# A change to a kernel

A Trainium2 kernel in raw Bass. Each change is traced through the code before it is run; then its result is given, and at the end why.

## The inputs

From the reference program:

~~~python
D_MODEL = 2048
BATCH = 1
SEQ = 128
DEPTH = 1
DEC_BATCH = 1
DEC_SEQ = 512
PAST_LEN = 128
GRID_W = 64
MIX_WIDTH = D_MODEL
GLA_WIDTH = MIX_WIDTH // 2
POOL_WIDTH = MIX_WIDTH - GLA_WIDTH
GLA_HEADS = 4
GLA_DV = GLA_WIDTH // GLA_HEADS
GLA_DK = GLA_DV // 2
GLA_KEY_WIDTH = GLA_HEADS * GLA_DK
GLA_GATE_RANK = 16
GLA_GATE_TEMP = 16.0
GLA_CHUNK = 64
POOL_WINDOWS = (2, 4, 8, 16)
POOL_GROUPS = len(POOL_WINDOWS)
POOL_GROUP_DIM = POOL_WIDTH // POOL_GROUPS
D_FF = ((8 * D_MODEL + 2) // 3 + 255) // 256 * 256
ALPHA = (2 * DEPTH) ** 0.25
BETA = (8 * DEPTH) ** -0.25
LN_EPS = 1e-5
Q_OFF = 0
K_OFF = Q_OFF + GLA_KEY_WIDTH
V_OFF = K_OFF + GLA_KEY_WIDTH
G_OFF = V_OFF + GLA_WIDTH
AF_OFF = G_OFF + GLA_WIDTH
AB_OFF = AF_OFF + GLA_GATE_RANK
P_OFF = AB_OFF + GLA_GATE_RANK
IN_WIDTH = P_OFF + POOL_WIDTH
kernel_name = 'hymba_gla_pool_dit_step'
_drawn_inputs = setup_inputs
def setup_inputs(seed: int = 0) -> dict:
    key = jax.random.key(seed)
    ks = jax.random.split(key, 22)
    nrm = lambda k, shape, s: jax.random.normal(k, shape, jnp.float32) * s
    return {
        'x_prompt': nrm(ks[0], (BATCH, SEQ, D_MODEL), 1.0),
        'x_sample': nrm(ks[1], (DEC_BATCH, DEC_SEQ, D_MODEL), 1.0),
        'state_gla': nrm(ks[2], (DEPTH, 2, DEC_BATCH, GLA_HEADS, GLA_DK, GLA_DV), 0.5),
        'c': nrm(ks[3], (DEC_BATCH, D_MODEL), 1.0),
        'c_ctx': nrm(ks[4], (D_MODEL,), 1.0),
        'ln_in_g': 1.0 + nrm(ks[5], (D_MODEL,), 0.05),
        'ln_in_b': nrm(ks[6], (D_MODEL,), 0.02),
        'w_ada': nrm(ks[7], (DEPTH, D_MODEL, 6 * D_MODEL), 0.5 * D_MODEL ** -0.5),
        'b_ada': nrm(ks[8], (DEPTH, 6 * D_MODEL), 0.02),
        'w_in': nrm(ks[9], (DEPTH, D_MODEL, IN_WIDTH), D_MODEL ** -0.5),
        'w_a2': nrm(ks[10], (DEPTH, 2, GLA_GATE_RANK, GLA_KEY_WIDTH), GLA_GATE_RANK ** -0.5),
        'b_a': nrm(ks[11], (DEPTH, 2, GLA_KEY_WIDTH), 0.5),
        'gla_norm_g': 1.0 + nrm(ks[12], (DEPTH, GLA_WIDTH), 0.05),
        'w_pool': nrm(ks[13], (DEPTH, POOL_GROUPS, POOL_GROUP_DIM, POOL_GROUP_DIM), POOL_GROUP_DIM ** -0.5),
        'pool_scale': 1.0 + nrm(ks[14], (DEPTH, POOL_WIDTH), 0.1),
        'w_out': nrm(ks[15], (DEPTH, MIX_WIDTH, D_MODEL), BETA * MIX_WIDTH ** -0.5),
        'ln1_g': 1.0 + nrm(ks[16], (DEPTH, D_MODEL), 0.05),
        'ln1_b': nrm(ks[17], (DEPTH, D_MODEL), 0.02),
        'w_gu': nrm(ks[18], (DEPTH, D_MODEL, 2 * D_FF), D_MODEL ** -0.5),
        'w_down': nrm(ks[19], (DEPTH, D_FF, D_MODEL), BETA * D_FF ** -0.5),
        'ln2_g': 1.0 + nrm(ks[20], (DEPTH, D_MODEL), 0.05),
        'ln2_b': nrm(ks[21], (DEPTH, D_MODEL), 0.02),
    }
def setup_inputs(seed=0):
    import zlib
    import numpy as np
    out = dict(_drawn_inputs(seed))
    spreads = {}
    factors = {'state_gla': 8.0,
     'gla_norm_g': 21.546,
     'pool_scale': 5.799,
     'ln1_b': 2.814,
     'ln2_b': 2.772}
    for name, (base, spread) in spreads.items():
        noise = np.random.default_rng([zlib.crc32(name.encode()), seed]).standard_normal(out[name].shape)
        drawn = base * np.exp(spread * noise) if base else spread * noise
        out[name] = __import__('jax').numpy.asarray(drawn.astype(out[name].dtype))
    for name, factor in factors.items():
        out[name] = (out[name] * factor).astype(out[name].dtype)
    return out
~~~

## The kernel

This version passes the check below. Parts that the changes do not touch are left out, as marked.

~~~python
import numpy as np
import concourse.bass as bass
from concourse import mybir
F32 = mybir.dt.float32
F32R = mybir.dt.float32r
U32 = mybir.dt.uint32
ALU = mybir.AluOpType
ACT = mybir.ActivationFunctionType
P = 128
D = 2048
KT = D // P
N_PROMPT, N_SAMPLE = 128, 512
# ... lines 13 to 34 left out
SC, SH = 0, 1
V_OFF, G_OFF, A_OFF, P_OFF = 1024, 2048, 3072, 3104
K_ARR = 2 * RANK + 1
def unit_plan():
# ... lines 39 to 42 left out
    def gate(h):
        return [("g", h, 0, G_OFF + h * DV), ("g", h, 1, G_OFF + h * DV + P)]
    plan += head(0)
    for h in range(1, HEADS):
        plan += gate(h - 1) + head(h)
    plan += [("p", j // 2, j % 2, P_OFF + j * P) for j in range(8)]
    plan += gate(HEADS - 1)
    return plan
PLAN = unit_plan()
assert len(PLAN) == N_IN
# ... lines 53 to 74 left out
W_U, W_MIX = 0, 10240
W_ROWS = (12800, 10240)
X_FIRST, S_TMP = 10240, 15360
D_RAW = 10240
DG = 4
N_DG = FB // DG
N_DOWN = 5 * N_DG
LAST_A, LAST_B = 3 * N_DG, 4 * N_DG
TAIL = 3
def down_unit(j):
    b, g = divmod(j, N_DG)
    return min(b, 3), g, ((0, TT), (0, TAIL), (TAIL, TT))[max(0, b - 2)]
HK = KT // 2
VER = HK * HALF
QUAD = HK * P
B11, B21, B22, T2, T3, T4, T1, B12 = range(8)
X_SLOT = {B21: 0, B22: 2, T2: 1, T3: 3}
SLOT_AFTER = (B21, T2, B22, T3)
PLAIN = 2
N_PLAIN, ITEMS = 8 * PLAIN, 6 * PLAIN
N_PROD = N_PLAIN + 7 * (FB - PLAIN)
N_ITEM = N_PROD - N_PLAIN + ITEMS
A11, A12, A21, A22, S1 = range(5)
W_OF = (A11, A12, A12, A11, A21, A22, S1)
PLAIN_Q = (A11, A21, A12, A22)
PLAIN_PAIR, PLAIN_HALF = (0, 1, 1, 0), (0, 0, 1, 1)
PLAIN_BANK = ((1, 2), (3, 4), (5, 6), (7, 0))
TURN_V, TURN_S = (0, 6), (7, 3, 7, 5)
def turn_bank_s(a):
    return TURN_S[a % 2 + (0 if a < HK else 2)]
def turned_of(engine, a):
    if a < 4:
        return (a if engine == "v" else 4 + a), 0
    if a < HK:
        return HK + (a - 4 if engine == "v" else a), 0
    return (a - HK if engine == "v" else a), 1
def prod_of(n):
    return PLAIN + (n - N_PLAIN) // 7, (n - N_PLAIN) % 7
LOW = 16384
PRO_ROW, PRO_TMP = 0, 1024
H_SCORE, H_ROW = 0, 2048
H_CARRY = 640
F_A, F_B, F_SIL, F_HF = 0, 640, 960, 1280
G_GATE, G_BIAS, G_LN = 0, 1024, 1536
HIGH = 2560
STEP = 2048
SECTIONS = ((1, SC), (0, SH))
FIRST_STEPS = 32
RING = 2
ADA = [(2, "row", 0), (4, "col", SC), (3, "col", SH), (5, "row", 1)]
X_AFTER = {0: 2, 1: 3, 2: 4}
UNIT_AFTER = {7: 0, 8: 1, 11: 2, 31: 3}
TURN_AFTER = {0: (0,), 1: (1,), 2: (2, 3), 3: (4,)}
FIRST_SLOT = (0, 1, 2, 3, 4, 5, 6, 7, 0, 1, 2, 5, 6, 7, 8, 0, 1, 2, 9, 6, 7, 8, 1, 6, 2, 9, 7, 8, 2, 9, 7, 8)
N_FIRST = 10
EARLY = 3
# ... lines 131 to 137 stand in the diff
        gap = [[], [], [], []]
        steps.append([n, gap])
    def put(n, quarter, *items):
        n, quarter = n + quarter // 4, quarter % 4
        steps[n][1][quarter].extend(items)
# ... lines 143 to 170 stand in the diff
            flat.append(("main", n, quarter))
# ... lines 172 to 181 stand in the diff
        uses = []
        for c in need.get(kind, ""):
            x = "AB".index(c)
            uses.append((x, used[x]))
            used[x] += 1
        out.append((kind, a, b, uses))
    fills.extend(used)
    return out
FILLS = []
SCHEDULE = add_pairs(make_schedule(), FILLS)
USES = {(kind, a, b): uses for kind, a, b, uses in SCHEDULE}
def stage_uses():
    out = []
    for kind, a, b, _ in SCHEDULE:
        if kind == "evac" and PLAN[a][0] in "vg":
            out.append((PLAN[a][0],) + PLAN[a][1:3])
        if kind == "poolmm":
            out += [("y", a, 0), ("y", a, 1)]
    return out
STAGE = stage_uses()
STAGE_AT = {key: i for i, key in enumerate(STAGE)}
def spills_before(i, slot):
    return sum(1 for k in range(i) if k % 2 == slot and STAGE[k][0] != "v")
def chunk_order(d):
    pr, sa = list(range(P_CH)), list(range(P_CH, NCH))
    return (pr, sa) if d == 0 else (pr[::-1], sa[::-1])
def state_slot(d):
    pr, sa = chunk_order(d)
    slots = {pr[1]: 0}
    slots.update({c: 1 + j for j, c in enumerate(sa)})
    return slots
def outer_col(i):
    return (i % 2) * 512 + (i % 4 // 2) * 256
FINAL = 9
def backbone(nc, x_all, state_gla, w_ada, w_in_b, wa2, w_pool_l, w_out, w_gu_b, w_down, consts,
             vecs, rcnt, rows, y_all, new_state):
    xn_d = nc.dram_tensor("normed_scratch", (TT, P, D), F32, kind="Internal").ap()
    hid_d = nc.dram_tensor("hidden_scratch", (FB, P, T), F32, kind="Internal").ap()
    mix_d = nc.dram_tensor("mixed_scratch", (KT, P, T), F32, kind="Internal").ap()
    gs_d = nc.dram_tensor("silu_g_scratch", (8, P, T), F32, kind="Internal").ap()
    mod_d = nc.dram_tensor("gates_scratch", (2, 2, D), F32, kind="Internal").ap()
    x_t = x_all.rearrange("(t p) d -> t p d", p=P)
    y_t = y_all.rearrange("(t p) d -> t p d", p=P)
    w_ada_v = w_ada.rearrange("(m k p) (g q c) -> g q m p k c", p=P, k=4, g=6, q=4)
    w_out_v = w_out.rearrange("(kg k p) (nb c) -> nb kg p k c", kg=4, k=4, p=P, nb=4)
    w_down_v = w_down.rearrange("(g k p) (nb c) -> nb g p k c", g=N_DG, k=DG, p=P, nb=4)
    perm = nc.alloc_sbuf_tensor("perm", [P, N_PERM], F32)
    with nc.sbuf_tensor("x_raw", [P, 2 * KT * T], F32) as x_raw:
        pass
    x_hi = nc.alloc_sbuf_tensor("x_hi", [P, KT, T], F32R)
    x_lo = nc.alloc_sbuf_tensor("x_lo", [P, KT, T], F32R)
    raw_w = nc.alloc_sbuf_tensor("raw_w", [P, 2, UNIT], F32)
    w_hi = nc.alloc_sbuf_tensor("w_hi", [P, 2, UNIT], F32R)
    w_lo = nc.alloc_sbuf_tensor("w_lo", [P, 2, UNIT], F32R)
    with nc.sbuf_tensor("low", [P, LOW], F32) as low:
        pass
# ... lines 238 to 328 left out
        at = F_HF + T * (b % 2) + HALF * half
# ... lines 330 to 374 left out
    state_in = sem("state_in")
    scanned = sem("scanned")
    final_state = sem("final_state")
    state_out = sem("state_out")
# ... lines 379 to 452 left out
        at = TAIL * P if j >= LAST_B else 0
# ... lines 454 to 456 left out
    def hid_raw(j):
        slot = lo(D_RAW + DG * T * (j % 2), DG * T).rearrange("p (k c) -> p k c", k=DG)
        return slot[:, :, hid_cols(j)[1]]
# ... lines 460 to 463 left out
    def scan_index(h, d):
        return 2 * h + d
# ... lines 466 to 470 left out
    def _(sp):
# ... lines 472 to 490 left out
        def load_ada(i):
# ... lines 492 to 496 left out
            sp.dma_start(ring_slot(i), w_ada_v[ADA[a // 4][0], a % 4, i % 4]).then_inc(ada_in[i % RING], 16)
# ... lines 498 to 510 left out
        for kind, a, b, uses in SCHEDULE:
            g = scan_index(a, b)
            if kind == "main" and b == 2 and a < 2:
                continue
# ... lines 515 to 518 left out
            elif kind == "ada":
                i = 4 * a + b
                if i + RING < ADA_STEPS:
                    load_ada(i + RING)
            elif kind == "row_store":
                x, k = USES["adasum", a, 0][0]
                sp.wait_ge(drained[x], k + 1)
                sp.dma_start(mod_d[ADA[a // 4][2], :, (a % 4) * 512:(a % 4) * 512 + 512],
                             high[0:2, H_ROW:H_ROW + 512]).then_inc(row_out, 16)
            elif kind == "wa":
                if a:
                    x, k = USES["gate", a - 1, 1][0]
# ... lines 531 to 533 left out
            elif kind == "state":
                if g:
                    for x, k in USES["mix", (g - 1) // 2, (g - 1) % 2]:
                        sp.wait_ge(filled[x], k + 1)
                sp.dma_start(lo(L_ST + 256, 256), state_gla[b, a]).then_inc(state_in, 16)
            elif kind == "final":
                sp.wait_ge(final_state, g + 1)
                sp.dma_start(new_state[b, a], lo(L_ST + FINAL * 256, 256)).then_inc(state_out, 16)
# ... lines 542 to 545 left out
            elif kind == "main" and b == 3 and PLAN[a][0] == "p" and PLAN[a][2] == 0:
                g = PLAN[a][1]
                if g:
                    for x, k in USES["poolmm", g - 1, 0]:
                        sp.wait_ge(filled[x], k + 1)
                else:
                    sp.wait_ge(ada_used, ADA_STEPS)
# ... lines 553 to 580 left out
        for x, k in USES["poolmm", 3, 0]:
# ... lines 582 to 584 left out
        for i in range(2, N_OUT):
# ... lines 586 to 588 left out
            if i == 3:
# ... lines 590 to 594 left out
                sp.wait_ge(state_out, 16 * 2 * HEADS)
# ... lines 596 to 699 left out
    def _(pool):
# ... lines 701 to 707 left out
        pool.wait_ge(ada_used, ADA_STEPS)
# ... lines 709 to 730 left out
    def _(act):
# ... lines 732 to 797 left out
            return ap[:, half * HALF:(half + 1) * HALF]
        def stage_slot(i):
            return lo(L_STAGE + (i % 2) * T, T)
        def stage_free(i):
            if i < 2:
                return
            key = STAGE[i - 2]
            if key[0] == "v":
                x, k = USES[("vT",) + key[1:]][0]
                act.wait_ge(filled[x], k + 1)
            else:
                act.wait_ge(spilled[i % 2], 16 * spills_before(i - 1, i % 2))
        def evac(n):
            kind, h, j, _ = PLAN[n]
            act.wait_ge(unit_used, n + 1)
            if n == 0:
                act.wait_ge(h_split, KT)
            if kind == "a":
                for half in range(2):
                    ins = nc.scalar.activation(half_of(low[0:2 * RANK, L_AT:L_AT + T], half),
                                               ps[0:2 * RANK, main_bank(n, half), 0:HALF], ACT.Copy)
                ins.then_inc(zin_evac, 1)
            elif kind in "qk":
                if h:
                    act.wait_ge(qe_done, 2 * h)
                    act.wait_ge(ke_done, 2 * h)
                dst = lo(L_Q if kind == "q" else L_K, T)
                for half in range(2):
                    ins = nc.scalar.activation(half_of(dst, half), zin(n, half), ACT.Copy,
                                               scale=DK ** -0.5 if kind == "q" else 1.0)
                ins.then_inc(zin_evac, 1)
            elif kind == "v":
                i = STAGE_AT["v", h, j]
                stage_free(i)
                for half in range(2):
                    ins = nc.scalar.activation(half_of(stage_slot(i), half), zin(n, half), ACT.Copy)
                ins.then_inc(zin_evac, 1)
            elif kind == "g":
                i = STAGE_AT["g", h, j]
                stage_free(i)
                for half in range(2):
                    ins = nc.scalar.activation(half_of(stage_slot(i), half), zin(n, half), ACT.Silu)
                ins.then_inc(zin_evac, 1)
                act.wait_ge(zin_evac, n + 1)
                act.dma_start(gs_d[2 * h + j], stage_slot(i)).then_inc(spilled[i % 2], 16)
            else:
                act.wait_ge(pads_zero, 1)
                jj = 2 * h + j
                if jj:
                    act.wait_ge(pooled, jj)
                grid = lo(L_PA + PPR, ROWS * PROW).rearrange("p (r c) -> p r c", r=ROWS)
                first = (HALF - N_PROMPT) // GRID_W
                nc.scalar.activation(lo(L_PA + PAD, N_PROMPT), zin(n, 0)[:, 0:N_PROMPT], ACT.Copy)
                nc.scalar.activation(grid[:, 0:first, PAD:PAD + GRID_W],
                                     zin(n, 0)[:, N_PROMPT:HALF].rearrange("p (r c) -> p r c", c=GRID_W),
                                     ACT.Copy)
                nc.scalar.activation(grid[:, first:ROWS, PAD:PAD + GRID_W],
# ... lines 855 to 861 stand in the diff
                    split_in(a + 3 if a < 2 else a + 2)
            elif kind == "vT":
                x, k = uses[0]
                if a and b == 0:
                    for xx, kk in USES["mix", a - 1, 1]:
                        act.wait_ge(filled[xx], kk + 1)
                act.wait_ge(filled[x], k + 1)
                nc.scalar.activation(tiles(lo(L_V, TT * DV), DV)[:, :, b * P:(b + 1) * P],
                                     tiles(pair(x)), ACT.Copy).then_inc(drained[x], 1)
            elif kind == "gate":
                x, k = uses[0]
                e = lo(L_E, T)
                act.wait_ge(gate_split, g + 1)
                nc.scalar.activation(e, pair(x), ACT.Abs).then_inc(drained[x], 1)
                act.wait_ge(drained[x], k + 1)
                link(nc.scalar.activation(e, e, ACT.Exp, scale=-1.0))
                nc.scalar.activation(e, e, ACT.Ln, bias=1.0).then_inc(softplus, 1)
            elif kind == "cum":
                act.wait_ge(bdiff, g + 1)
                nc.scalar.activation(cols(C_DEC, NCH), cols(C_BL, NCH), ACT.Exp, scale=GATE_SCALE)
                nc.scalar.activation(lo(L_E, T), lo(L_LA, T), ACT.Exp, scale=GATE_SCALE).then_inc(expb, 1)
                nc.scalar.activation(lo(L_E3, T), lo(L_E3, T), ACT.Exp, scale=GATE_SCALE).then_inc(expd, 1)
                act.wait_ge(qe_done, g + 1)
                nc.scalar.activation(lo(L_E, T), lo(L_LA, T), ACT.Exp, scale=-GATE_SCALE).then_inc(expn, 1)
            elif kind == "score":
                x, k = uses[1]
                act.wait_ge(filled[x], k + 1)
                act.wait_ge(expn, g + 1)
                nc.scalar.activation(lo(L_LA, T), pair(x), ACT.Copy).then_inc(drained[x], 1)
            elif kind == "square":
                for x, k in USES["mix", a, 1]:
                    act.wait_ge(drained[x], k + 1)
                nc.scalar.activation(lo(L_E, 2 * T), lo(L_O, 2 * T), ACT.Square).then_inc(squared, 1)
            elif kind == "norm":
                x, k = uses[0]
                act.wait_ge(filled[x], k + 1)
                nc.scalar.activation(lo(L_LA, T), pair(x), ACT.Ln, scale=1.0 / DV,
                                     bias=cols(C_EPS, 1)).then_inc(drained[x], 1)
                act.wait_ge(drained[x], k + 1)
                nc.scalar.activation(lo(L_LA, T), lo(L_LA, T), ACT.Exp, scale=-0.5).then_inc(rms_done, 1)
            elif kind == "poolmm":
                for blk, (x, k) in enumerate(uses):
                    i = STAGE_AT["y", a, blk]
                    stage_free(i)
                    act.wait_ge(filled[x], k + 1)
                    nc.scalar.activation(stage_slot(i), pair(x), ACT.Copy,
                                         scale=vec(V_PSC + 2 * a + blk, 1)).then_inc(drained[x], 1)
                    act.wait_ge(drained[x], k + 1)
                    act.dma_start(mix_d[8 + 2 * a + blk], stage_slot(i)).then_inc(spilled[i % 2], 16)
            elif kind == "adarow":
                act.wait_ge(ada_used, 4 * a + 4)
                rows_out = sum(1 for i in range(a) if ADA[i // 4][1] == "row")
                if a and ADA[(a - 1) // 4][1] == "row":
                    act.wait_ge(row_out, 16 * rows_out)
                elif a:
                    xx, kk = USES["adacol", a - 1, 0][0]
                    act.wait_ge(filled[xx], kk + 1)
                nc.scalar.activation(high[:, H_ROW:H_ROW + 512], ps[:, 3, :], ACT.Copy).then_inc(ada_row, 1)
            elif kind == "adasum":
                x, k = uses[0]
# ... lines 922 to 1085 left out
    def _(dve):
# ... lines 1087 to 1104 left out
        def affine(t, tile, gain, shift, done, n):
            dve.wait_ge(normed, n)
            link(nc.vector.tensor_tensor(tile, tile, gain, ALU.mult))
            nc.vector.tensor_tensor(tile, tile, shift, ALU.add).then_inc(done, 1)
# ... lines 1109 to 1118 left out
        def add_bias(i, q, dst, src, done):
            bias = b_ada_col[:, i, 4 * q:4 * q + 4].unsqueeze(2).to_broadcast([P, 4, 2])
            nc.vector.tensor_tensor(dst, src, bias, ALU.add).then_inc(done, 1)
# ... lines 1122 to 1134 left out
        def split_tile(src, k, done):
            link(nc.vector.tensor_copy(x_hi[:, k, :], src))
            nc.vector.tensor_tensor(x_lo[:, k, :], src, x_hi[:, k, :].bitcast(F32),
                                    ALU.subtract).then_inc(done, 1)
# ... lines 1139 to 1148 left out
                add_bias(section, q, mod_col[:, section, 4 * q:4 * q + 4, :],
                         ps[:, 6 + g, 0:8].rearrange("p (k c) -> p k c", c=2), mod_cols)
            dve.wait_ge(mod_cols, 2 * q + 2)
            fold_norm(V_LNIN, 4 * q, 4)
            if q == 0:
                split_rest(0)
            for k in range(4 * q, 4 * q + 4):
                dve.wait_ge(h_tmp, k + 1)
                split_tile(high[:, PRO_TMP + (k % 2) * T:PRO_TMP + (k % 2) * T + T], k, h_split)
            if q == 0:
                split_rest(1)
        def pool_tile(grp, j):
            w = WINDOWS[grp]
            jj = 2 * grp + j
            out = lo(L_POOLED + j * T, T)
            rc = lo(L_RC, T)
            pa, pb, pc = L_PA, L_PB, L_PC
            if jj >= 2:
                for x, k in USES["poolmm", grp - 1, 0]:
                    dve.wait_ge(filled[x], k + 1)
            if j == 0:
                dve.wait_ge(pool_in, 32 * (grp + 1))
            src, n, s, dst = lo(pa, PPR), PPR, 1, pb
            while s < w:
                n -= s
                link(nc.vector.tensor_tensor(lo(dst, n), src[:, 0:n], src[:, s:s + n], ALU.add))
                src, dst, s = lo(dst, n), (pc if dst == pb else pb), 2 * s
            at = PAD - w // 2
            link(nc.vector.tensor_tensor(out[:, 0:N_PROMPT], src[:, at:at + N_PROMPT],
                                         rc[:, 0:N_PROMPT], ALU.mult))
            nc.vector.tensor_tensor(out[:, 0:N_PROMPT], out[:, 0:N_PROMPT], lo(pa + PAD, N_PROMPT),
                                    ALU.subtract)
            grid = lo(pa + PPR, ROWS * PROW).rearrange("p (r c) -> p r c", r=ROWS)
            src, n, s, dst = grid, PROW, 1, pb
            while s < w:
                n -= s
                nxt = lo(dst, ROWS * PROW).rearrange("p (r c) -> p r c", r=ROWS)
                link(nc.vector.tensor_tensor(nxt[:, :, 0:n], src[:, :, 0:n], src[:, :, s:s + n], ALU.add))
                src, dst, s = nxt, (pc if dst == pb else pb), 2 * s
            run = lo(dst, ROWS * GRID_W).rearrange("p (r c) -> p r c", r=ROWS)
            link(nc.vector.tensor_copy(run[:, 0, :], src[:, 0, at:at + GRID_W]))
            for r in range(1, ROWS):
                link(nc.vector.tensor_tensor(run[:, r, :], run[:, r - 1, :], src[:, r, at:at + GRID_W],
                                             ALU.add))
            o2 = out[:, N_PROMPT:T].rearrange("p (r c) -> p r c", r=ROWS)
            up = min(w // 2 - 1, ROWS - 1)
            if up:
                nc.vector.tensor_copy(o2[:, ROWS - up:ROWS, :],
                                      run[:, ROWS - 1:ROWS, :].to_broadcast([P, up, GRID_W]))
            link(nc.vector.tensor_copy(o2[:, 0:ROWS - up, :], run[:, up:ROWS, :]))
            off = w // 2 + 1
            if off < ROWS:
                link(nc.vector.tensor_tensor(o2[:, off:ROWS, :], o2[:, off:ROWS, :],
                                             run[:, 0:ROWS - off, :], ALU.subtract))
            link(nc.vector.tensor_tensor(out[:, N_PROMPT:T], out[:, N_PROMPT:T], rc[:, N_PROMPT:T],
                                         ALU.mult))
# ... lines 1205 to 1211 stand in the diff
                x, k = uses[0]
                grp = a // 4
                slot = ADA[grp][2]
                dve.wait_ge(filled[x], k + 1)
                q = a % 4
                add_bias(2 + slot, q, mod_col[:, slot, 4 * q:4 * q + 4, :],
                         pair(x, 8).rearrange("p (k c) -> p k c", c=2), drained[x])
            elif kind == "gate":
                x, k = uses[0]
                dve.wait_ge(filled[x], k + 1)
                if heads_normed:
                    dve.wait_ge(o_normed, 2 * heads_normed)
                nc.vector.tensor_scalar(lo(L_LA, T), pair(x), 0.0, None, ALU.min).then_inc(gate_split, 1)
                dve.wait_ge(gate_split, g + 1)
                dve.wait_ge(softplus, g + 1)
                nc.vector.tensor_tensor(lo(L_LA, T), lo(L_LA, T), lo(L_E, T),
                                        ALU.subtract).then_inc(la_ready, 1)
                dve.wait_ge(la_ready, g + 1)
                dve.wait_ge(carry_set, 2)
                for half in range(2):
                    la = scan_order(lo(L_LA + HALF * half, HALF), b)
                    ins = nc.vector.tensor_tensor_scan(la, carry, la, 0.0, ALU.mult, ALU.add)
                ins.then_inc(summed, 1)
            elif kind == "cum":
                dve.wait_ge(summed, g + 1)
                at = CHUNK - 1 if b == 0 else 0
                bt = tiles(lo(L_LA, T), CHUNK)
                link(nc.vector.tensor_copy(cols(C_BL, NCH).unsqueeze(2), bt[:, :, at:at + 1]))
                nc.vector.tensor_tensor(tiles(lo(L_E3, T), CHUNK),
                                        cols(C_BL, NCH).unsqueeze(2).to_broadcast([P, NCH, CHUNK]),
                                        bt, ALU.subtract).then_inc(bdiff, 1)
                dve.wait_ge(expb, g + 1)
                nc.vector.tensor_tensor(lo(L_QE, T), lo(L_Q, T), lo(L_E, T), ALU.mult).then_inc(qe_done, 1)
                dve.wait_ge(expd, g + 1)
                nc.vector.tensor_tensor(lo(L_E3, T), lo(L_K, T), lo(L_E3, T), ALU.mult).then_inc(kd_done, 1)
                dve.wait_ge(expn, g + 1)
                nc.vector.tensor_tensor(lo(L_KE, T), lo(L_K, T), lo(L_E, T), ALU.mult).then_inc(ke_done, 1)
            elif kind == "score":
                (xa, ka), (xb, kb) = uses
                dve.wait_ge(filled[xa], ka + 1)
                dve.wait_ge(filled[xb], kb + 1)
                masked = lo(L_E3, T) if b else high[:, H_SCORE:H_SCORE + T]
                link(nc.vector.memset(masked, 0.0))
                mask = tri(b).bitcast(U32).unsqueeze(1).to_broadcast([P, TT, P])
                nc.vector.copy_predicated(tiles(masked), mask, tiles(pair(xa))).then_inc(drained[xa], 1)
                if b:
# ... lines 1258 to 1273 stand in the diff
                    up = pair(x, 1024)[:, at:at + 256]
                    decay = cols(C_DEC + c, 1)
                    if i == 0:
                        ins = nc.vector.tensor_copy(st(0), up)
                    elif i == 1:
                        ins = nc.vector.scalar_tensor_tensor(st(FINAL), st(0), decay, up, ALU.mult, ALU.add)
                    else:
                        ins = nc.vector.scalar_tensor_tensor(st(i), st(i - 1), decay, up, ALU.mult, ALU.add)
                    if i == 1:
                        ins.then_inc(final_state, 1)
                    elif i % 4 == 3 or i == len(order) - 1:
                        ins.then_inc(drained[x], 1)
                        dve.wait_ge(drained[x], k + 1)
                    else:
                        link(ins)
            elif kind == "mix":
                for dv, (x, k) in enumerate(uses):
                    o = lo(L_O + dv * T, T)
                    dve.wait_ge(filled[x], k + 1)
                    if b == 0:
                        if a:
                            dve.wait_ge(o_out, 16 * a)
                        nc.vector.tensor_copy(o[:, CHUNK:T], pair(x)[:, CHUNK:T]).then_inc(drained[x], 1)
                    else:
                        xx, kk = USES["mix", a, 0][dv]
                        dve.wait_ge(drained[xx], kk + 1)
                        nc.vector.tensor_copy(o[:, 0:CHUNK], pair(x)[:, 0:CHUNK])
                        nc.vector.tensor_tensor(o[:, CHUNK:T], o[:, CHUNK:T], pair(x)[:, CHUNK:T],
                                                ALU.add).then_inc(drained[x], 1)
            elif kind == "norm":
                dve.wait_ge(rms_done, a + 1)
                for dv in range(2):
                    o = lo(L_O + dv * T, T)
                    nc.vector.scalar_tensor_tensor(o, o, vec(V_NORM + 2 * a + dv, 1), lo(L_LA, T),
                                                   ALU.mult, ALU.mult).then_inc(o_normed, 1)
                heads_normed += 1
            elif kind == "pool":
                n = [i for i, p in enumerate(PLAN) if p[:3] == ("p", a, b)][0]
                dve.wait_ge(zin_evac, n + 1)
                pool_tile(a, b)
        n_in = [0, 0]
        for i in range(KT):
            kt = KG_ORDER[i // 4] * 4 + i % 4
            if i == KT - 4:
                dve.wait_ge(unit_used, N_IN)
            elif i % 4 == 0:
                dve.wait_ge(last_part, i // 4 + 1)
            base = W_MIX + (i % 2) * 2 * T
            n_in[i % 2] += 32 if kt < 8 else 16
            dve.wait_ge(mix_in[i % 2], n_in[i % 2])
            if kt < 8:
                link(nc.vector.tensor_tensor(lo(base, T), lo(base, T), lo(base + T, T), ALU.mult))
            split_tile(lo(base, T), kt, mix_split)
            if i in (5, 9, 13):
                split_rest(N_IN + 1 + (i - 5) // 4)
        def prod_rest(n):
# ... lines 1330 to 1333 left out
        xa, ka = USES["adacol", 11, 0][0]
# ... lines 1335 to 1337 left out
        def evac_out(nb, t):
            i = TT * nb + t
            gate = gate_row(nb, 0 if t == 0 else 1)
# ... lines 1341 to 1346 left out
            link(nc.vector.tensor_tensor(acc, acc, gate, ALU.mult))
# ... lines 1348 to 1612 left out
    def _(pe):
# ... lines 1614 to 1625 left out
        def ada_step(bank, tile, m, done):
# ... lines 1627 to 1629 left out
            ins.then_inc(done, 1)
        def main_part(n, b):
            part = KG_ORDER[b] if n == N_IN - 1 else b
            for half in range(2):
                for k in range(4 * part, 4 * part + 4):
                    first, last = b == 0 and k % 4 == 0, b == 3 and k % 4 == 3
                    wh = w_part(0, n)[:, k * P:(k + 1) * P]
                    wl = w_part(1, n)[:, k * P:(k + 1) * P]
                    out = ps[:, main_bank(n, half), 0:HALF]
                    xh = x_hi[:, k, half * HALF:(half + 1) * HALF]
                    xl = x_lo[:, k, half * HALF:(half + 1) * HALF]
                    if n < EARLY and half == 0:
                        pe.wait_ge(h_split, k + 1)
                    if n >= EARLY and first:
                        i = 2 * (n - EARLY) + half
                        pe.wait_ge(zin_evac, 1 if i < 2 else 2 if i == 2 else 4 + (i - 3) // 2)
                    mm(out, wh, xh, start=first, stop=False)
                    mm(out, wh, xl, start=False, stop=False)
                    ins = mm(out, wl, xh, start=False, stop=last)
            if b == 3:
                ins.then_inc(unit_used, 1)
            elif n == N_IN - 1:
                ins.then_inc(last_part, 1)
        def first_cols(i):
            pe.wait_ge(mod_rows, i + 1)
            pe.wait_ge(sums_ready, 1)
            for k in range(4):
                c = PRO_ROW + 512 * (i % 2) + k * P
                ins = mm(ps[:, 6 + i % 2, 2 * k:2 * k + 2], high[:, c:c + P], group_sum,
                         start=True, stop=True)
            ins.then_inc(mod_turned, 1)
        used = [0] * N_FIRST
        for i in range(FIRST_STEPS):
            n = FIRST_SLOT[i]
            used[n] += 1
            q, m = i // 8, i % 4
            pe.wait_ge(first_in[n], 16 * used[n])
            if m == 0 and i >= 8:
                pe.wait_ge(mod_cols, i // 4 - 1)
            ada_step(6 + i // 4 % 2, first_slot(n), m, first_used)
            for t in TURN_AFTER.get(i, ()):
                turn_x(t)
            if i % 8 == 4:
                first_cols(i // 4 - 1)
            elif i % 8 == 7:
                first_cols(i // 4)
            if q and i % 8 in (2, 5, 7):
                u = (2, 5, 7).index(i % 8)
                pe.wait_ge(split_done, u + 1)
                main_part(u, q - 1)
        for u in range(EARLY):
            main_part(u, 3)
        def pair_mm(x, n, c, w, rhs, start, stop, **kw):
            return mm(pair(x, 1024)[:, c:c + n], w, rhs, start=start, stop=stop, **kw)
        def take(x, k):
            if k:
                pe.wait_ge(drained[x], k)
# ... lines 1687 to 1693 stand in the diff
                if a >= EARLY:
                    main_part(a, b)
            elif kind == "ada":
                i = 4 * a + b
                if i == 0:
                    pe.wait_ge(zin_evac, 2)
                elif b == 0:
                    pe.wait_ge(ada_row, a)
                pe.wait_ge(ada_in[i % RING], 16 * (i // RING + 1))
                ada_step(3, ring_slot(i), b, ada_used)
            elif kind == "vT":
                x, k = uses[0]
                n = [i for i, p in enumerate(PLAN) if p[:3] == ("v", a, b)][0]
                pe.wait_ge(zin_evac, n + 1)
                take(x, k)
                src = L_STAGE + (STAGE_AT["v", a, b] % 2) * T
                for t in range(TT):
                    ins = nc.tensor.transpose(pair(x)[:, t * P:(t + 1) * P], lo(src + t * P, P), ident)
                ins.then_inc(filled[x], 1)
            elif kind == "gate":
                x, k = uses[0]
                pe.wait_ge(zin_evac, 1)
                pe.wait_ge(ones_row, 1)
                pe.wait_ge(wa_in, 16 * (a + 1))
                take(x, k)
                for c, n in ((0, 512), (512, T - 512)):
                    ins = pair_mm(x, n, c, low[0:K_ARR, L_WA + b * P:L_WA + (b + 1) * P],
                                  low[0:K_ARR, L_AT + c:L_AT + c + n], True, True)
                ins.then_inc(filled[x], 1)
            elif kind == "score":
                (xa, ka), (xb, kb) = uses
                pe.wait_ge(kd_done, g + 1)
                take(xb, kb)
                for t in range(TT):
                    ins = nc.tensor.transpose(pair(xb)[:, t * P:(t + 1) * P], lo(L_E3 + t * P, P), ident)
                ins.then_inc(filled[xb], 1)
                pe.wait_ge(ke_done, g + 1)
                take(xa, ka)
# ... lines 1732 to 1738 stand in the diff
                    pe.wait_ge(drained[xv], kv + 1)
# ... lines 1740 to 1746 stand in the diff
                    t = c // 2
                    ins = pair_mm(x, 256, outer_col(i), low[r:r + CHUNK, L_LA + t * P:L_LA + (t + 1) * P],
                                  low[r:r + CHUNK, L_V + t * DV:L_V + (t + 1) * DV], True, True)
                    if i % 4 == 3 or i == len(order) - 1:
                        ins.then_inc(filled[x], 1)
            elif kind == "mix":
# ... lines 1753 to 1759 stand in the diff
                    for t in range(TT):
                        inter = [c for c in (2 * t, 2 * t + 1) if c in slots]
                        if b:
                            ins = pair_mm(x, P, t * P, lo(L_V + t * DV + dv * P, P), lo(L_E3 + t * P, P),
                                          True, False, skip_group_check=True)
                        for c in inter:
                            ins = pair_mm(x, CHUNK, c * CHUNK, lo(L_ST + slots[c] * 256 + dv * P, P),
                                          lo(L_QE + c * CHUNK, CHUNK), b == 0, b == 0 or c == inter[-1],
                                          skip_group_check=True)
                    ins.then_inc(filled[x], 1)
            elif kind == "norm":
                x, k = uses[0]
                pe.wait_ge(squared, a + 1)
                take(x, k)
                for c, n in ((0, 512), (512, T - 512)):
                    for dv in range(2):
                        ins = pair_mm(x, n, c, ones, lo(L_E + dv * T + c, n), dv == 0, dv == 1)
                ins.then_inc(filled[x], 1)
            elif kind == "poolmm":
                pe.wait_ge(pooled, 2 * a + 2)
                pe.wait_ge(pool_in, 32 * (a + 1))
                for blk, (x, k) in enumerate(uses):
                    take(x, k)
                    for c, n in ((0, 512), (512, T - 512)):
                        for c2 in range(2):
                            ins = pair_mm(x, n, c, lo(L_WP + c2 * 256 + blk * P, P),
                                          lo(L_POOLED + c2 * T + c, n), c2 == 0, c2 == 1)
                    ins.then_inc(filled[x], 1)
            elif kind == "adasum":
                x, k = uses[0]
                pe.wait_ge(ada_row, a + 1)
                take(x, k)
                mm(pair(x, 512)[0:2, :], group_sum, high[:, H_ROW:H_ROW + 512],
                   start=True, stop=True).then_inc(filled[x], 1)
            elif kind == "adacol":
                x, k = uses[0]
                pe.wait_ge(ada_row, a + 1)
                take(x, k)
                for kk in range(4):
                    ins = mm(pair(x, 8)[:, 2 * kk:2 * kk + 2], high[:, H_ROW + kk * P:H_ROW + (kk + 1) * P],
                             group_sum, start=True, stop=True)
                ins.then_inc(filled[x], 1)
        pe.wait_ge(zin_evac, N_IN)
        for x in range(2):
            pe.wait_ge(drained[x], FILLS[x])
        for nb in range(4):
            for kg in range(4):
                u = N_IN + 4 * nb + kg
                s = (u - 1) % 2
                pe.wait_ge(split_done, u + 1)
                for t in range(TT):
                    i = TT * nb + t
                    if kg == 0 and i >= 7:
                        pe.wait_ge(out_evac, i - 6)
                    for k in range(4):
                        kt = KG_ORDER[kg] * 4 + k
# ... lines 1816 to 1852 left out
        def product(out, w, v, n, first, last):
            for k in range(HK):
# ... lines 1855 to 1866 left out
                ins = mm(out, wl, version(v, 0, k), start=False, stop=last and k == HK - 1)
# ... lines 1868 to 1958 left out
def kernel(x_prompt, x_sample, state_gla, c, c_ctx, ln_in_g, ln_in_b, w_ada, b_ada, w_in, w_a2, b_a,
# ... lines 1960 to 1967 left out
    def col(v):
# ... lines 1969 to 1973 left out
    vecs = np.concatenate(
        [col(gla_norm_g[0]), col(pool_scale[0]), col(ln_in_g), col(ln_in_b), col(ln1_g[0]), col(ln1_b[0]),
         col(b6[1]), col(b6[0]), col(b6[4]), col(b6[3]),
         np.stack([col(c_ctx), col(c[0])], axis=2).reshape(P, 2 * KT)], axis=1)
# ... lines 1978 to 2000 left out
    args["y_all"] = nc.dram_tensor("y_all", (T, D), F32, kind="ExternalOutput").ap()
    args["new_state"] = nc.dram_tensor("new_state", (2, HEADS, DK, DV), F32, kind="ExternalOutput").ap()
    backbone(nc, **args)
    got = run_bass_kernel_spmd(nc, [arrays], core_ids=[0]).results[0]
    y, state = got["y_all"], got["new_state"]
    return y[None, :N_PROMPT], y[None, N_PROMPT:], state[None, :, None]
~~~

## The check

Each version is built for the chip and then run in the instruction-level simulator with its race detector on. The run must end, and the outputs must be finite and agree with the reference within bounds. A version can fail by a data race, a semaphore race, a deadlock, NaN or inf, wrong values, a read of memory that it has not written, or a refusal by the build. The simulator fills memory that was never written with NaN and refuses most reads of bytes that still belong to an earlier tile.

## Change 1, to the kernel above

~~~diff
--- before.py
+++ after.py
@@ -131,7 +131,7 @@
 W_THIRD = 12288
 N_ADA = 16
 ADA_STEPS = 4 * N_ADA
-ADA_FROM, ADA_TO = 12, 92
+SLOT, INNER = ("slot", 0, 0), ("slot", 1, 0)
 def make_schedule():
     steps = []
     for n, (kind, h, j, _) in enumerate(PLAN):
@@ -143,28 +143,19 @@
     where = {(k, h, j): n for n, (k, h, j, _) in enumerate(PLAN)}
     for h in range(HEADS):
         after_k = 4 * (where["k", h, 0] + 1)
-        for at, item in ((1, ("wa", h, 0)), (2, ("state", h, 0)), (4, ("gate", h, 0)),
-                         (5, ("vT", h, 0)), (6, ("cum", h, 0)), (8, ("score", h, 0)),
-                         (9, ("vT", h, 1)), (10, ("outer", h, 0)), (12, ("mix", h, 0)),
-                         (12, ("gate", h, 1)), (14, ("state", h, 1)), (14, ("final", h, 0)),
-                         (15, ("cum", h, 1)), (17, ("score", h, 1)), (20, ("outer", h, 1)),
-                         (23, ("mix", h, 1)), (24, ("final", h, 1)), (25, ("square", h, 0)),
+        for at, item in ((1, ("wa", h, 0)), (2, ("state", h, 0)), (2, SLOT), (4, ("gate", h, 0)), (4, SLOT),
+                         (6, ("vT", h, 0)), (6, SLOT), (8, ("score", h, 0)), (8, SLOT),
+                         (10, ("vT", h, 1)), (10, SLOT), (12, ("outer", h, 0)), (12, INNER), (12, ("outer9", h, 0)),
+                         (14, ("mix", h, 0)), (14, SLOT), (14, ("gate", h, 1)), (14, ("final", h, 0)),
+                         (16, ("state", h, 1)), (16, SLOT), (18, ("score", h, 1)), (18, SLOT),
+                         (21, ("outer", h, 1)), (21, INNER), (21, ("outer9", h, 1)),
+                         (24, ("mix", h, 1)), (24, SLOT), (24, ("final", h, 1)), (25, ("square", h, 0)),
                          (26, ("norm", h, 0)), (29, ("o_store", h, 0))):
             put(0, after_k + at, item)
     for j in range(8):
         put(where["p", j // 2, j % 2], 4, ("pool", j // 2, j % 2))
     for g in range(4):
         put(where["p", g, 1], 7, ("poolmm", g, 0))
-    for i in range(ADA_STEPS):
-        at = ADA_FROM + i * (ADA_TO - ADA_FROM) // ADA_STEPS
-        put(0, at, ("ada", i // 4, i % 4))
-        if i % 4 == 3:
-            put(0, at, ("adarow", i // 4, 0))
-            if ADA[i // 16][1] == "col":
-                put(0, at + 1, ("adacol", i // 4, 0))
-            else:
-                put(0, at + 1, ("adasum", i // 4, 0))
-                put(0, at + 2, ("row_store", i // 4, 0))
     flat = []
     for n, gap in steps:
         for quarter in range(4):
@@ -172,10 +163,33 @@
             if quarter == 3:
                 flat.append(("evac", n, 0))
             flat.extend(gap[quarter])
-    return flat
+    return with_modulation(flat)
+def with_modulation(flat):
+    out, done, behind = [], 0, []
+    for item in flat:
+        if item not in (SLOT, INNER):
+            out.append(item)
+            continue
+        last = None
+        if done < ADA_STEPS:
+            out += [("ada", done // 4, done % 4), ("ada", done // 4, done % 4 + 1)]
+            done += 2
+            last = done // 4 - 1 if done % 4 == 0 else None
+        if item == SLOT:
+            for a in behind:
+                if ADA[a // 4][1] == "col":
+                    out.append(("adacol", a, 0))
+                else:
+                    out += [("adasum", a, 0), ("row_store", a, 0)]
+            behind = []
+        if last is not None:
+            out.append(("adarow", last, 0))
+            behind.append(last)
+    assert done == ADA_STEPS and not behind
+    return out
 def add_pairs(flat, fills):
     used = [0, 0]
-    need = {"gate": "A", "score": "AB", "outer": "ABA", "mix": "AB", "norm": "A",
+    need = {"gate": "A", "score": "AB", "outer": "AB", "outer9": "A", "mix": "AB", "norm": "A",
             "vT": "B", "poolmm": "AB", "adasum": "B", "adacol": "A"}
     out = []
     for kind, a, b in flat:
@@ -855,7 +869,7 @@
                                      zin(n, 1).rearrange("p (r c) -> p r c", c=GRID_W),
                                      ACT.Copy).then_inc(zin_evac, 1)
         for kind, a, b, uses in SCHEDULE:
-            g = scan_index(a, b) if kind in ("gate", "cum", "score", "outer", "mix") else 0
+            g = scan_index(a, b) if kind in ("gate", "cum", "score", "outer", "outer9", "mix") else 0
             if kind == "evac":
                 evac(a)
                 if a != 2:
@@ -1205,7 +1219,7 @@
             nc.vector.tensor_tensor(o2, o2, grid[:, :, PAD:PAD + GRID_W], ALU.subtract).then_inc(pooled, 1)
         heads_normed = 0
         for kind, a, b, uses in SCHEDULE:
-            g = scan_index(a, b) if kind in ("gate", "cum", "score", "outer", "mix") else 0
+            g = scan_index(a, b) if kind in ("gate", "cum", "score", "outer", "outer9", "mix") else 0
             if kind == "main" and b == 0 and a and a != 2:
                 split_rest(3 if a == 1 else a + 1)
             elif kind == "adacol":
@@ -1258,16 +1272,19 @@
                     dve.wait_ge(drained[xa], ka + 1)
                     nc.vector.tensor_tensor(masked, masked, high[:, H_SCORE:H_SCORE + T],
                                             ALU.add).then_inc(scores_summed, 1)
-            elif kind == "outer":
+            elif kind in ("outer", "outer9"):
                 pr, sa = chunk_order(b)
                 order = pr + sa[:-1]
                 def st(i):
                     return lo(L_ST + 256 * i, 256)
-                if g:
-                    dve.wait_ge(state_out, 16 * g)
-                dve.wait_ge(state_in, 16 * (g + 1))
+                if kind == "outer":
+                    if g:
+                        dve.wait_ge(state_out, 16 * g)
+                    dve.wait_ge(state_in, 16 * (g + 1))
                 for i, c in enumerate(order):
-                    x, k = uses[i // 4]
+                    if (i < 8) != (kind == "outer"):
+                        continue
+                    x, k = uses[i % 8 // 4]
                     if i % 4 == 0:
                         dve.wait_ge(filled[x], k + 1)
                     at = outer_col(i)
@@ -1687,7 +1704,7 @@
             elif x == 0:
                 pe.wait_ge(zin_evac, EARLY)
         for kind, a, b, uses in SCHEDULE:
-            g = scan_index(a, b) if kind in ("gate", "cum", "score", "outer", "mix") else 0
+            g = scan_index(a, b) if kind in ("gate", "cum", "score", "outer", "outer9", "mix") else 0
             if kind == "main":
                 if b == 0:
                     pe.wait_ge(split_done, a + 1)
@@ -1732,7 +1749,7 @@
                 for t in range(TT):
                     ins = pair_mm(xa, P, t * P, lo(L_KE + t * P, P), lo(L_QE + t * P, P), True, True)
                 ins.then_inc(filled[xa], 1)
-            elif kind == "outer":
+            elif kind in ("outer", "outer9"):
                 xs, ks = USES["score", a, b][1]
                 pe.wait_ge(drained[xs], ks + 1)
                 for xv, kv in (USES["vT", a, 0][0], USES["vT", a, 1][0]):
@@ -1740,7 +1757,9 @@
                 pr, sa = chunk_order(b)
                 order = pr + sa[:-1]
                 for i, c in enumerate(order):
-                    x, k = uses[i // 4]
+                    if (i < 8) != (kind == "outer"):
+                        continue
+                    x, k = uses[i % 8 // 4]
                     if i % 4 == 0:
                         take(x, k)
                     r = CHUNK * (c % 2)
@@ -1753,7 +1772,7 @@
                 slots = state_slot(b)
                 if b:
                     pe.wait_ge(scores_summed, a + 1)
-                for xo, ko in USES["outer", a, b]:
+                for xo, ko in USES["outer", a, b] + USES["outer9", a, b]:
                     pe.wait_ge(drained[xo], ko + 1)
                 for dv, (x, k) in enumerate(uses):
                     take(x, k)
~~~

### Trace

1. The hunks in diff order:
 - Constants: `ADA_FROM, ADA_TO` give way to the markers `SLOT` and `INNER`.
 - Per-head list in `make_schedule`: new offsets for `state`, `gate`, `vT`, `score`, `outer` and `mix`, added markers and `outer9`, and the loop placing the `ada` items removed.
 - `with_modulation`: expands the markers into `ada`, `adarow`, `adacol`, `adasum` and `row_store`. `need` gives `outer` "AB" and `outer9` "A" (PSUM pairs A and B).
 - ACT loop: `g` is also computed for `outer9`.
 - DVE loop: the same `g`, and the outer handler splits at i = 8. It touches `L_ST`, `filled`, `drained`, `state_in` and `state_out`.
 - PE loop: the same `g`, the same split, and `mix` waits over both uses lists.

2. Marker count. One head has SLOT at 2, 4, 6, 8, 10, 14, 16, 18, 24 and INNER at 12, 21, so 11 markers. Four heads give 44. Each consumes two ada steps while `done < 64`, so 32 are needed. The 32nd is head 2's tenth marker, the INNER at 21. It sets `last = 15` and `behind = [15]`, and the SLOT at 24 empties it. `assert done == ADA_STEPS and not behind` holds.

3. Does an odd or even marker mix up the rows in `H_ROW`?
 - Marker 2: ada (0,2), (0,3), then `adarow 0`. Marker 3: ada (1,0), (1,1), then `adasum 0` and `row_store 0`. Marker 4 ends with `adarow 1`.
 - Middle trip: marker 16 ends with `adarow 7`. Marker 17 is head 1's INNER: it emits ada (8,0), (8,1) and leaves `behind = [7]`. Marker 18 emits ada (8,2), (8,3), then row 7's consumer, then `adarow 8`.
 - Each consumer precedes the next `adarow`. ACT also waits on `row_out` or the `adacol` fill. PE at b == 0 waits `ada_row >= a`, whose increment stands earlier in the list. This closes.

4. The outer split. `order` has `P_CH` prompt chunks plus the sample chunks less one: T = 640 and CHUNK = 64 give 10 chunks, so 9 entries.
 - `outer` takes i = 0..7: `uses[0]` for 0..3 and `uses[1]` for 4..7. `outer9` takes i = 8: `uses[8 % 8 // 4] = uses[0]`, its own A use.
 - Drains: i = 3, i = 7 and i = 8 (`i == len(order) - 1`), one per fill. PE fills on the same conditions.
 - i = 1 increments `final_state` once, inside `outer`. i = 8 reads `st(7)`, and DVE has already waited on the drain of i = 7. Counts agree.

5. `mix` on PE: `USES["outer", a, b] + USES["outer9", a, b]` concatenates two lists, giving three waits. Both keys exist in SCHEDULE before `mix`. It closes.

6. Which items does the list still contain? The old list had `(6, ("cum", h, 0))` and `(15, ("cum", h, 1))`, both among the removed lines. The added lines hold `wa`, `state`, `gate`, `vT`, `score`, `outer`, `outer9`, `mix`, `final`, `square`, `norm`, `o_store` and markers. None holds `cum`. Is it supplied elsewhere? The remaining `put` calls place `pool` and `poolmm`. The flattening adds `main` and `evac`. `with_modulation` adds only modulation items. `add_pairs` iterates what it receives. So SCHEDULE has no `cum` entry for any head or direction.

7. Was its work moved into another handler? The cum branches are not in the diff.
 - ACT's `elif kind == "cum"` is printed as the code that increments `expb`, `expd` and `expn`.
 - DVE's `elif kind == "cum"` writes `L_QE`, `L_E3` and `L_KE`, incrementing `bdiff`, `qe_done`, `kd_done` and `ke_done`.
 - The `gate` branches end with `softplus` on ACT and `summed` on DVE. They contain none of those increments, and no hunk edits them.
 With no `cum` item, neither cum branch is entered.

8. Follow head 0, direction 0, g = 0.
 - PE does `gate` and fills pair A. ACT writes |x| into `L_E` and reaches `softplus = 1`. DVE reaches `gate_split = 1`, `la_ready = 1`, `summed = 1`.
 - PE does `vT (0,0)` into B, and ACT drains it.
 - PE then reaches `score` and executes `pe.wait_ge(kd_done, g + 1)`, i.e. kd_done >= 1. The printed increment is `.then_inc(kd_done, 1)` in DVE's cum branch, never issued. kd_done stays 0.
 - ACT at `score` waits `filled[x]` for B, which PE would increment after that wait, then `expn >= 1`, also never incremented.
 - DVE at `score` waits `dve.wait_ge(filled[xa], ka + 1)`, behind the same PE wait.

9. Could something else release PE? All later increments by PE come after the wait in its own program, and a semaphore wait at the head of its stream holds them. Later `evac` of q and k for h = 1 also wait `qe_done` and `ke_done` at 2. Left-out stretches might mention these names, but the diff edits none of them, and the passing code's wait values g + 1 match exactly one increment per cum item. Nothing replaces the lost ones.

10. Anything failing earlier, at build or before this point? No printed `USES[...]` lookup asks for a `cum` key. `STAGE` uses only `evac` and `poolmm`. The marker tuples unpack nowhere after expansion, since both are replaced. Operands and sizes are unchanged.

11. Races ahead of the stuck wait. Modulation starts at marker 1, offset 2 past the head 0 key unit. PE waits `zin_evac >= 2` before bank 3 is written, and `ada_in` for each ring slot. `adasum 0` takes B after `vT (0,0)`: `take(x, k)` waits its drain. The `H_ROW` store waits `drained[x]`. Nothing unordered shows in the printed lines.

12. Weighing. The outer split and the modulation placement count out correctly. The dropped `cum` entries are certain on every schedule: the first `score` on PE waits for `kd_done`, which no issued instruction raises, and ACT and DVE pile up behind it. The L_QE and L_KE reads lie beyond waits that never pass, so no bad value is reached. The forecast is a hang at head 0's first score.

Verdict before the run: it deadlocks (chance of passing: 2 in 100).

### Result

The version deadlocked.

~~~text
DeadlockException: Deadlock detected!
simulate(): machine quiescent with 8 timeline(s) still parked — deadlock:
  Core 0: PE is stuck at I-8741 (EventSemaphore, just before kernel.py:1745): kd_done (Sem157) is 0 and must be >= 1. Nothing found on this core adds to it.
  Core 0: PL is stuck at I-1290 (Memset, kernel.py:723): ada_used (Sem177) is 6 and must be >= 64. PE I-8758 (Matmult, kernel.py:1645) would add 1, but comes 15 instructions after I-8741, where PE is stuck; 57 more instructions would add to it.
  Core 0: DVE is stuck at I-4436 (EventSemaphore, just before kernel.py:1268): pair_a_filled (Sem141) is 1 and must be >= 2. PE I-8753 (Matmult, kernel.py:1700) would add 1, but comes 11 instructions after I-8741, where PE is stuck; 54 more instructions would add to it.
  Core 0: ACT is stuck at I-2079 (EventSemaphore, just before kernel.py:904): pair_b_filled (Sem142) is 2 and must be >= 3. PE I-8746 (Matmult, kernel.py:1745) would add 1, but comes 5 instructions after I-8741, where PE is stuck; 41 more instructions would add to it.
  Core 0: SP is stuck at I-152 (DMACopy, kernel.py:511): ada_used (Sem177) is 6 and must be >= 7. PE I-8758 (Matmult, kernel.py:1645) would add 1, but comes 15 instructions after I-8741, where PE is stuck; 57 more instructions would add to it.
~~~

## Trying a fix

Steps 6 to 8 found it: PE at I-8741 wants `kd_done` (Sem157) >= 1 and finds 0 with no adder, because SCHEDULE holds no `cum`. The repair restores one `cum` per head and direction between `gate` and `score`, at offsets 6 and 16.

~~~diff
--- before.py
+++ after.py
@@ -145,8 +145,8 @@
         after_k = 4 * (where["k", h, 0] + 1)
         for at, item in ((1, ("wa", h, 0)), (2, ("state", h, 0)), (2, SLOT), (4, ("gate", h, 0)), (4, SLOT),
-                         (6, ("vT", h, 0)), (6, SLOT), (8, ("score", h, 0)), (8, SLOT),
+                         (6, ("vT", h, 0)), (6, ("cum", h, 0)), (6, SLOT), (8, ("score", h, 0)), (8, SLOT),
                          (10, ("vT", h, 1)), (10, SLOT), (12, ("outer", h, 0)), (12, INNER), (12, ("outer9", h, 0)),
                          (14, ("mix", h, 0)), (14, SLOT), (14, ("gate", h, 1)), (14, ("final", h, 0)),
-                         (16, ("state", h, 1)), (16, SLOT), (18, ("score", h, 1)), (18, SLOT),
+                         (16, ("state", h, 1)), (16, ("cum", h, 1)), (16, SLOT), (18, ("score", h, 1)), (18, SLOT),
                          (21, ("outer", h, 1)), (21, INNER), (21, ("outer9", h, 1)),
                          (24, ("mix", h, 1)), (24, SLOT), (24, ("final", h, 1)), (25, ("square", h, 0)),
~~~

Each `score` again finds its increments of `kd_done`, `ke_done` and `expn`, and each `cum` stands after the `gate` that raises `summed`. Offset 16 should precede the next head's q evacuation, which waits for `qe_done`. Marker counts and PSUM pair uses stay as they were. The remaining risk is a fault in the split outer or the moved modulation that the hang hid; the waits count out, so a pass is likely. Chance of passing: 90 in 100.

The patched version passed the check.

The pass confirms that the patched program ends with correct values; the patched version was not run on a chip. The patch cures the fault: the missing work is issued again. It gives up nothing of the change. Other offsets between `gate` and `score`, such as 15 for the second direction, would keep the order of `gate`, `cum` and `score`. The forecast's remark on the next head's q evacuation rests on the left-out `head` lines.

## Why change 1 failed

The rule, from the code and confirmed by the message: a wait whose only producer is never issued cannot be met. Before the change, `(6, ("cum", h, 0))` and `(15, ("cum", h, 1))` stood between each `gate` and its `score`. A chip would hang too. The Trainium skill's page on debugging hangs names unsatisfiable semaphore waits as a usual cause. A chip was not run.

The trace in hindsight. The trace's forecast was right. Steps 6 and 8 decided it. One detail of step 6 is false: it counts `norm` and `o_store` among the added lines, but they stand on an unchanged context line of the diff. Its conclusion does not depend on that, since that line holds no `cum` either. Step 4's CHUNK = 64 agrees with the reference's `GLA_CHUNK`; the kernel's own definition is left out. Step 9 leaves open whether left-out stretches raise `kd_done`; the message reports that nothing was found on the core that does. Steps 3, 4 and 11, on the modulation rows, the split `outer` and the pair order, concern code that the patched version keeps, and it passed. The trace named no second fault, and the run showed none.

To carry over. When a change rewrites a hand-written schedule list that drives several engines' handlers, compare the items before and after, by kind and by count, and for each missing item find the waits that only its branches satisfy.
